# A change to a kernel

A Trainium2 kernel in raw Bass. Each change is traced through the code before it is run; then its result is given, and at the end why.

## The inputs

From the reference program:

~~~python
D_MODEL = 1024
BATCH = 1
SEQ = 256
DEPTH = 1
CHUNK = 64
N_META = 16
Q_BLOCK = 128
EPS = 1e-6
GLA_HEADS = 4
GLA_DK = 64
GLA_DV = 128
GLA_GATE_RANK = 16
GLA_TAU = 16.0
GLA_QK = GLA_HEADS * GLA_DK
GLA_VW = GLA_HEADS * GLA_DV
MLA_HEADS = 4
MLA_Q_RANK = 256
MLA_KV_RANK = 128
MLA_NOPE = 128
MLA_ROPE = 64
MLA_V = 128
MLA_OUT = MLA_HEADS * MLA_V
ROPE_BASE = 10000.0
D_MIX = GLA_VW + MLA_OUT
IN_WIDTHS = (GLA_QK, GLA_QK, GLA_VW, GLA_VW, GLA_GATE_RANK, MLA_Q_RANK, MLA_KV_RANK, MLA_ROPE)
D_IN = sum(IN_WIDTHS)
N_GROUPS = 8
EXPERTS_PER_GROUP = 8
N_EXPERTS = N_GROUPS * EXPERTS_PER_GROUP
TOP_K = 2
D_EXPERT = 512
MOE_BLOCK = 128
DEPTH_2 = 2
N_MEM = 256
N_MIXERS = 2
D_MIX_2 = D_MODEL
XA_HEADS = 4
XA_HEAD_DIM = D_MODEL // 16
D_XA = XA_HEADS * XA_HEAD_DIM
D_TOK = D_MIX_2 - D_XA
CONV_WIDTH = 3
ML_HEADS = 4
ML_HEAD_DIM = D_TOK // ML_HEADS
ML_CHUNK = 64
QK_CONV_WIDTH = 4
D_FF = 256 * int(math.ceil(8 * D_MODEL / 3 / 256))
LN_EPS = 1e-5
def setup_inputs(seed=0):
    out = dict(first_inputs(seed))
    for name, value in second_inputs(seed + 1).items():
        if name != "x":
            out[name + "_2"] = value
    return out
def setup_inputs(seed=0):
    import zlib
    import numpy as np
    out = dict(_drawn_inputs(seed))
    spreads = {}
    factors = {'gla_out_norm': 17.936,
     'mla_q_norm': 5.203,
     'mla_kv_norm': 6.314,
     'router_group_b': 33.719,
     'router_expert_b': 21.985,
     'head_norm_g_2': 29.938,
     'gla_b_a': 3.688,
     'ffn_norm': 7.242}
    for name, (base, spread) in spreads.items():
        noise = np.random.default_rng([zlib.crc32(name.encode()), seed]).standard_normal(out[name].shape)
        drawn = base * np.exp(spread * noise) if base else spread * noise
        out[name] = __import__('jax').numpy.asarray(drawn.astype(out[name].dtype))
    for name, factor in factors.items():
        out[name] = (out[name] * factor).astype(out[name].dtype)
    return out
~~~

## The kernel

This version passes the check below. Parts that the changes do not touch are left out, as marked.

~~~python
import numpy as np
from contextlib import ExitStack
import concourse.bass as bass
from concourse import mybir
F32 = mybir.dt.float32
I32 = mybir.dt.int32
ALU = mybir.AluOpType
ACT = mybir.ActivationFunctionType
AX = mybir.AxisListType
P = 128
D = 1024
KD = D // P
S = 256
TT = S // P
META = 16
L = S + META
# ... lines 17 to 21 left out
GH, DK, DV = 4, 64, 128
RANK, TAU = 16, 16.0
# ... lines 24 to 28 left out
NG, EG, NE, DE = 8, 8, 64, 512
# ... lines 30 to 37 left out
SLOTS = 8
XCHUNKS = 3 * NE
XH, XD = 4, 64
NM = 256
# ... lines 42 to 85 left out
V_ROUTE = counts("h0", "h1", "u0", "u1", "ut0", "ut1", "gexp", "dexp", "hot", "cmp", "table")
class Front:
    def __init__(self, K, M, E, Y):
        self.K, self.M, self.E, self.Y, self.nc, self.ps, self.dram = K, M, E, Y, K.nc, K.ps, K.dram
        sem = K.sem
        self.ld = {n: sem("f_ld_" + n) for n in ("x0", "x1", "small", "params", "a", "lat", "k", "q", "v", "r", "out", "mem", "kv")}
        self.made, self.shown, self.masked = sem("f_made"), sem("f_shown"), sem("f_masked")
        self.turned, self.proj, self.gla, self.mla, self.mem, self.route = (
            sem("f_" + n) for n in ("turned", "proj", "gla", "mla", "mem", "route"))
        self.a_norm, self.a_proj, self.a_gla, self.a_mla, self.a_mem, self.a_route = (
            sem("f_a_" + n) for n in ("norm", "proj", "gla", "mla", "mem", "route"))
        self.v_u, self.v_ut, self.v_gla, self.v_mla, self.v_route = (sem("f_v_" + n) for n in ("u", "ut", "gla", "mla", "route"))
    def sync(self, sp):
        K, M, Y, ld, dram = self.K, self.M, self.Y, self.ld, self.dram
        w_in = dram["w_in"][0].rearrange("(k p) n -> p k n", p=P)
        wqb = dram["mla_w_qb"][0].rearrange("(k p) (h n) -> k p h n", p=P, h=MH)
        def params(dst, src):
            sp.dma_start(dst, src).then_inc(ld["params"], 16)
        for t in range(TT):
            sp.dma_start(K.h[:, t, :], dram["x"][0, t * P:(t + 1) * P, :]).then_inc(ld[f"x{t}"], 16)
        sp.dma_start(M.Wa[:, :, 0:ROPE], w_in[:, :, C_KR:C_KR + ROPE]).then_inc(ld["a"], 16)
        sp.dma_start(M.Wa[:, :, ROPE:ROPE + RANK], w_in[:, :, C_A:C_A + RANK]).then_inc(ld["a"], 16)
        sp.dma_start(M.Wlat[:, :, :], w_in[:, :, C_QL:C_QL + QR + KVR]).then_inc(ld["lat"], 16)
        sp.dma_start(M.Wk[:, :, :], w_in[:, :, C_K:C_K + GH * DK]).then_inc(ld["k"], 16)
        sp.dma_start(M.Wq[:, :, :], w_in[:, :, C_Q:C_Q + GH * DK]).then_inc(ld["q"], 16)
        sp.dma_start(M.Wv[:, :, :], w_in[:, :, C_V:C_V + GH * DV]).then_inc(ld["v"], 16)
# ... lines 112 to 118 left out
        for half in range(2):
            lo = half * ROPE
            for dst, src in ((slice(META, L), slice(0, S)), (slice(0, META), slice(S, L))):
                params(M.cos[lo:lo + ROPE, dst], dram["rope_cos"][:, src])
                params(M.sin[lo:lo + HR, dst], dram["rope_sin"][HR:ROPE, src])
                params(M.sin[lo + HR:lo + ROPE, dst], dram["rope_sin"][0:HR, src])
        sp.dma_start(M.Wr[:, :, :], w_in[:, :, C_R:C_R + GH * DV]).then_inc(ld["r"], 16)
# ... lines 126 to 129 left out
        params(M.fng[:, :], dram["ffn_norm"][0].rearrange("(p k) -> p k", k=KD))
        sp.wait_ge(self.turned, 4)
        sp.dma_start(Y.mem[:, :, :], dram["mem_2"][0].rearrange("(t p) d -> p t d", p=P)).then_inc(ld["mem"], 16)
        sp.dma_start(K.wout[:, :, :], dram["w_out"][0].rearrange("(k p) n -> p k n", p=P)).then_inc(ld["out"], 16)
# ... lines 134 to 150 stand in the diff
        uS = M.uT
        us = M.uT[:, :, META:L]
        def group(o, lhs, rhs):
            for k in range(KD):
                i = pe.matmul(o, lhs(k), rhs(k), start=(k == 0), stop=(k == KD - 1))
            return i
# ... lines 157 to 167 left out
        pe.wait_ge(ld["a"], 32)
        pe.wait_ge(self.v_ut, 5)
        group(ps[0:ROPE + RANK, 5, 0:L], lambda k: M.Wa[:, k, :], lambda k: uS[:, k, :]).then_inc(self.proj, 1)
        pe.wait_ge(ld["lat"], 16)
        group(ps[:, 6, 0:L], lambda k: M.Wlat[:, k, QR:QR + KVR], lambda k: uS[:, k, :]).then_inc(self.proj, 1)
        for m in range(2):
            i = group(ps[:, 7, m * S:(m + 1) * S], lambda k: M.Wlat[:, k, m * P:(m + 1) * P], lambda k: us[:, k, :])
        i.then_inc(self.proj, 1)
        pe.wait_ge(ld["small"], 112)
# ... lines 177 to 180 left out
        pe.wait_ge(ld["k"], 16)
        for pair in range(2):
            group(ps[:, 2 + pair, 0:L], lambda k: M.Wk[:, k, pair * P:(pair + 1) * P], lambda k: uS[:, k, :]).then_inc(self.proj, 1)
# ... lines 184 to 190 left out
        pe.wait_ge(ld["q"], 16)
# ... lines 192 to 195 left out
        pe.wait_ge(ld["v"], 16)
        group(ps[:, 1, :], lambda k: us[:, k, 0:P], lambda k: M.Wv[:, k, :]).then_inc(self.proj, 1)
        pe.wait_ge(ld["params"], 16 * N_PARAMS)
# ... lines 199 to 204 left out
        group(ps[:, 2, :], lambda k: us[:, k, P:S], lambda k: M.Wv[:, k, :]).then_inc(self.proj, 1)
# ... lines 206 to 244 left out
        pe.wait_ge(ld["mem"], 16)
        for t in range(TT):
            pe.wait_ge(self.a_mla, A_MLA["qn"] if t == 0 else A_MLA["vv"])
            for k in range(KD):
                i = pe.transpose(ps[:, 4 + 2 * t + k // 4, (k % 4) * P:(k % 4 + 1) * P], Y.mem[:, t, k * P:(k + 1) * P], K.ident[:, :])
            i.then_inc(self.mem, 1)
        pe.wait_ge(ld["r"], 16)
        for n in range(2):
            pe.wait_ge(self.a_mem, 2)
            for hh in (2 * n, 2 * n + 1):
                i = group(ps[:, 4 + n, (hh % 2) * S:(hh % 2 + 1) * S], lambda k: M.Wr[:, k, hh * P:(hh + 1) * P], lambda k: us[:, k, :])
            i.then_inc(self.proj, 1)
        pe.wait_ge(self.a_gla, A_GLA["kem"])
        for n, (b, lo) in enumerate(((3, 0), (3, S), (0, 0), (0, S))):
            for hh in range(GH):
                pair, par = divmod(hh, 2)
                o = ps[64 * par:64 * (par + 1), b, lo + pair * P:lo + (pair + 1) * P]
                cols = slice(pair * P + 64 * par, pair * P + 64 * (par + 1))
# ... lines 263 to 276 left out
                if hh % 2:
                    i.then_inc(self.mla, 1)
        pe.wait_ge(self.a_mem, 4)
        scores(0, lambda hh: (6 + hh // 2, (hh % 2) * S), META + P)
# ... lines 281 to 296 stand in the diff
            for hh in range(GH):
                pair, par = divmod(hh, 2)
                o = lambda a, z: ps[:, 3 * (hh // 2), (hh % 2) * S + a:(hh % 2) * S + z]
                pe.matmul(o(t * P, (t + 1) * P), M.v[:, t, hh * DV:(hh + 1) * DV], M.att[:, t, hh, :], start=True, stop=False)
                for c in (2 * t, 2 * t + 1):
                    i = pe.matmul(o(c * CH, (c + 1) * CH), M.st[:, c, pair, :], M.qz[:, pair, par, c * CH:(c + 1) * CH],
# ... lines 303 to 327 left out
        pe.wait_ge(ld["out"], 16)
# ... lines 329 to 334 left out
        pe.wait_ge(self.a_mla, A_MLA["y"])
        for t in range(TT):
            for n in range(2):
                for k in range(4, KD):
# ... lines 339 to 369 stand in the diff
        pe.matmul(ps[0:1, 7, 0:OVER_QUADS * QUAD], K.ones[0:NE, 0:1], M.cmp[:, :], start=True, stop=True).then_inc(self.route, 1)
    def scalar(self, a):
        K, M, Y, ps, ld, dram = self.K, self.M, self.Y, self.ps, self.ld, self.dram
        def copy(dst, src, sem, **kw):
            a.activation(dst, src, ACT.Copy, **kw).then_inc(sem, 1)
        two = lambda b, n: ps[:, b:b + 2, 0:n]
        for dst, src in ((M.hM[:, :], dram["meta_tokens"]), (M.mixg[:, :], dram["mix_norm"][0].rearrange("(k p) -> p k", p=P)),
# ... lines 377 to 380 left out
            a.dma_start(dst, src, allow_slow_non_contiguous=True).then_inc(ld["small"], 16)
# ... lines 382 to 386 left out
        for t in range(TT):
            a.wait_ge(ld[f"x{t}"], 16)
            K.ac(a, a.activation(M.junk[:, :], K.h[:, t, :], ACT.Square, scale=D ** -0.5, accum_out=M.ss[:, t:t + 1]))
            inverse_root(M.rs[:, t:t + 1], M.ss[:, t:t + 1], P).then_inc(self.a_norm, 1)
        a.wait_ge(ld["small"], 112)
        K.ac(a, a.activation(M.junk[0:META, :], M.hM[:, :], ACT.Square, scale=D ** -0.5, accum_out=M.ssM[:, :]))
# ... lines 393 to 396 left out
        a.wait_ge(self.proj, PROJ["kv"])
# ... lines 398 to 434 left out
        for half in range(2):
            r = slice(64 * half, 64 * (half + 1))
            copy(M.ke_t[r, :, half, :], ps[r, 3, :].rearrange("p (t n) -> p t n", t=TT), self.a_gla)
# ... lines 438 to 441 left out
        for t in range(TT):
            a.wait_ge(self.mem, t + 1)
            for b in range(2):
                copy(Y.memT[:, 4 * b:4 * b + 4, t * P:(t + 1) * P], ps[:, 4 + 2 * t + b, :].rearrange("p (k n) -> p k n", k=4), self.a_mem)
# ... lines 446 to 449 left out
        for qt in range(TT):
            for hh in range(MH):
# ... lines 452 to 454 left out
                src = ps[:, 6 + hh // 2, (hh % 2) * S:(hh % 2) * S + META + P] if qt == 0 else ps[:, (1, 2, 4, 5)[hh], 0:L]
                a.activation(M.sc[:, n, 0:src.shape[1]], src, ACT.Exp, bias=M.mx[:, n:n + 1], scale=SCALE,
# ... lines 457 to 466 left out
        copy(M.pTb[:, :, :], ps[:, 2, :].rearrange("p (h t) -> p h t", h=MH), self.a_mla)
        copy(M.pTm[:, :, P:S], ps[0:META, 4, :].rearrange("p (h t) -> p h t", h=MH), self.a_mla)
        for n in range(2):
            a.wait_ge(self.gla, GLA["on0"] + n)
# ... lines 471 to 497 stand in the diff
        G8 = lambda ap, n: ap.unsqueeze(2).broadcast_to([P, TT, n])
        natural = lambda t, b: ps[:, 2 * t + b, :].rearrange("p (k n) -> p k n", k=4)
        v.memset(K.ones4[:, :], 1.0)
        v.memset(K.eps[:, 1:2], LN_EPS)
# ... lines 502 to 529 left out
        v.wait_ge(ld["params"], 16 * N_PARAMS)
# ... lines 531 to 550 left out
        for par in range(2):
# ... lines 552 to 595 left out
        for t in range(TT):
            v.wait_ge(self.route, ROUTE["h0"] + t)
            v.tensor_tensor(K.h[:, t, :], K.h[:, t, :], ps[:, 4 + 2 * t:6 + 2 * t, :].rearrange("p b n -> p (b n)"),
                            ALU.add).then_inc(self.v_route, 1)
        for t in range(TT):
            v.wait_ge(self.a_route, t + 1)
            v.tensor_scalar(K.u[:, t, :].rearrange("p (k n) -> p k n", k=KD), K.h[:, t, :].rearrange("p (n k) -> p k n", k=KD),
                            M.rs[:, t:t + 1], None, ALU.mult).then_inc(self.v_route, 1)
        for t in range(TT):
# ... lines 605 to 609 left out
            i.then_inc(self.v_route, 1)
# ... lines 611 to 615 left out
        v.tensor_tensor(M.ge8[:, :, :], gl, G8(M.t0[:, :], NG), ALU.subtract).then_inc(self.v_route, 1)
# ... lines 617 to 630 left out
        v.tensor_tensor(M.ee[:, :], M.m2[:, :], M.m1[:, :], ALU.subtract).then_inc(self.v_route, 1)
# ... lines 632 to 636 left out
        v.tensor_tensor(M.hot[:, :, :], M.x1[:, :, :], M.x2[:, :, :], ALU.add).then_inc(self.v_route, 1)
# ... lines 638 to 662 left out
    def bounds(self, v):
        K, M, ps = self.K, self.M, self.ps
# ... lines 665 to 668 left out
        v.tensor_scalar(M.cmp[:, :], K.iota[0:NE, 0:OVER_QUADS * QUAD], M.ecol[:, 0:1], None, ALU.is_ge).then_inc(self.v_route, 1)
    def table(self, v):
        K, M, ps = self.K, self.M, self.ps
        v.wait_ge(self.route, ROUTE["be"])
        v.tensor_scalar(K.table[:, 0:OVER_QUADS * QUAD], ps[0:1, 7, 0:OVER_QUADS * QUAD], float(NE - 1), None, ALU.min)
        v.tensor_copy(K.table[:, OVER_QUADS * QUAD:OVER_QUADS * QUAD + 1], M.ends[0:1, NE - 1:NE]).then_inc(self.v_route, 1)
    def gpsimd(self, g):
        K, M = self.K, self.M
# ... lines 677 to 693 left out
        K.pc(g, g.affine_select(out=K.earlier[:, :], in_=K.ones[:, :], compare_op=ALU.is_gt, fill=0.0, base=0, pattern=[[1, P]],
                                channel_multiplier=-1))
# ... lines 696 to 720 left out
class Experts:
    def __init__(self, K, E, N, X, front):
        sem = K.sem
        self.front = front
        self.K, self.E, self.N, self.X, self.nc, self.ps = K, E, N, X, K.nc, K.ps
        self.spent = sem("e_spent")
        (self.select, self.x_mm, self.x_out, self.mix_mm, self.mix_out, self.gate_out, self.hid, self.h_mm, self.h_out, self.y_out,
         self.c_mm, self.summed) = (sem("e_" + n) for n in ("select", "x_mm", "x_out", "mix_mm", "mix_out", "gate_out", "hid", "h_mm",
                                                            "h_out", "y_out", "c_mm", "summed"))
        self.ld_ln, self.ln_mm, self.ln_out, self.ld_rows = sem("e_ld_ln"), sem("e_ln_mm"), sem("e_ln_out"), sem("e_ld_rows")
        self.o_arrived = [sem("o_arrived0"), sem("o_arrived1")]
        (self.o_gate_mm, self.o_up_mm, self.o_done, self.o_select, self.o_x_mm, self.o_x_out, self.o_mix_out, self.o_gate, self.o_hid,
         self.o_h_mm, self.o_h_out, self.o_y, self.o_c_mm, self.o_chain, self.o_reuse, self.o_summed) = (
            sem("o_" + n) for n in ("gate_mm", "up_mm", "done", "select", "x_mm", "x_out", "mix_out", "gate", "hid", "h_mm", "h_out",
                                    "y", "c_mm", "chain", "reuse", "summed"))
    def over(self, eng):
        n = OVER_QUADS * QUAD
        eng.wait_ge(self.front.v_route, V_ROUTE["table"])
        return eng.value_load(self.K.table[0:1, n:n + 1], min_val=0, max_val=OVER_BLOCKS)
    def sync(self, sp):
        K, E = self.K, self.E
        src = [K.dram["expert_w_" + kind][0].rearrange("e (p k) n -> e p (k n)", p=P) for kind in ("gate", "up", "down")]
# ... lines 743 to 759 left out
    def tensor(self, pe):
        K, E, N, ps = self.K, self.E, self.N, self.ps
# ... lines 762 to 771 left out
        def into(b, slot0, x):
            for k in range(KD):
                for j in range(QUAD):
                    i = pe.matmul(ps[SLOT * j:SLOT * (j + 1), b, :], E.xT[:, x, k, SLOT * j:SLOT * (j + 1)],
                                  E.W[:, slot0 + j, k * DE:(k + 1) * DE], start=(k == 0), stop=(k == KD - 1))
            return i
        def out_of(slot0):
            for f in range(4):
                for c in range(2):
                    for j in range(QUAD):
                        i = pe.matmul(ps[SLOT * j:SLOT * (j + 1), 2 + c, :], E.hT[:, f, SLOT * j:SLOT * (j + 1)],
                                      E.W[:, slot0 + j, f * D + c * 512:f * D + (c + 1) * 512], start=(f == 0), stop=(f == 3))
            return i
        def turn_hid():
            for f in range(4):
                i = pe.transpose(ps[:, 0, f * P:(f + 1) * P], E.hid[:, f::4], K.ident[:, :])
            return i
        def combine(x, t):
            for c in range(2):
                i = pe.matmul(ps[:, 6 - 2 * t + c, :], E.mixT[:, x, t, :], E.y[:, c * 512:(c + 1) * 512], start=True, stop=True)
            return i
        def pick(q):
# ... lines 794 to 797 left out
            if q:
                pe.wait_ge(self.mix_out, q)
# ... lines 800 to 803 left out
        pick(0)
        self.front.blocks(pe)
        for q in range(QUADS):
            at = 3 * QUAD * q
            pe.wait_ge(self.x_out, 2 * q + 2)
            if q == 0:
                pe.wait_ge(self.mix_out, 1)
            wait_four(at)
# ... lines 812 to 817 stand in the diff
                pe.transpose(ps[:, 7, 0:104], N.lnr[:, :], K.ident[0:104, 0:104])
                pe.transpose(ps[:, 7, 104:170], N.cqr[:, :], K.ident[0:66, 0:66]).then_inc(self.ln_mm, 1)
            wait_four(at + QUAD)
            into(1, (at + QUAD) % SLOTS, q % 2).then_inc(self.spent, QUAD)
            pe.wait_ge(self.hid, q + 1)
            turn_hid().then_inc(self.h_mm, 1)
            pe.wait_ge(self.h_out, q + 1)
            wait_four(at + 2 * QUAD)
            out_of((at + 2 * QUAD) % SLOTS).then_inc(self.spent, QUAD)
            if q == 0:
# ... lines 828 to 833 stand in the diff
            combine(q % 2, 1).then_inc(self.c_mm, 1)
            if q == OVER_AT - 1:
                x = q % 2
                used = self.over(pe)
# ... lines 838 to 855 left out
    def scalar(self, a):
        K, E, N, ps, dram = self.K, self.E, self.N, self.ps, self.K.dram
        def mix_copy(x):
            return a.activation(E.mixT[:, x, :, :], ps[:, 6, 0:TT * P].rearrange("p (t n) -> p t n", t=TT), ACT.Copy)
        def mix_out(q):
            a.wait_ge(self.mix_mm, q + 1)
            mix_copy(q % 2).then_inc(self.mix_out, 1)
        a.dma_start(N.lnr[0:8, :], dram["final_norm"].rearrange("(k p) -> k p", p=P)).then_inc(self.ld_ln, 16)
        a.dma_start(N.lnr[8:56, :], dram["ln_g_2"].rearrange("l i (k p) -> (l i k) p", p=P)).then_inc(self.ld_ln, 16)
        a.dma_start(N.lnr[56:104, :], dram["ln_b_2"].rearrange("l i (k p) -> (l i k) p", p=P)).then_inc(self.ld_ln, 16)
        a.dma_start(N.cqr[0:18, :], dram["conv_w_2"][0].rearrange("j (i p) -> (j i) p", p=P)).then_inc(self.ld_ln, 16)
        a.dma_start(N.cqr[18:66, :], dram["qk_conv_w_2"][0].rearrange("j (i p) -> (j i) p", p=P)).then_inc(self.ld_ln, 16)
        mix_out(0)
        for q in range(QUADS):
            at = 3 * QUAD * q
            a.wait_ge(self.spent, at + QUAD)
# ... lines 872 to 878 stand in the diff
                a.activation(N.lnT[:, :], ps[:, 7, 0:170], ACT.Copy).then_inc(self.ln_out, 1)
            a.wait_ge(self.h_mm, q + 1)
            a.activation(E.hT[:, :, :], ps[:, 0, :].rearrange("p (f n) -> p f n", f=4), ACT.Copy).then_inc(self.h_out, 1)
            if q == QUADS - 1:
                a.activation(N.warm[:, :], K.eps[:, 3:4], ACT.Sqrt)
            a.wait_ge(self.spent, at + 3 * QUAD)
            a.activation(E.y[:, :], ps[:, 2:4, :].rearrange("p b n -> p (b n)"), ACT.Copy).then_inc(self.y_out, 1)
            if q == OVER_AT - 1:
                x = q % 2
                used = self.over(a)
                with a.Fori(0, OVER_QUADS) as o:
                    with a.If(used > o * QUAD):
# ... lines 891 to 895 left out
                        a.activation(E.hT[:, :, :], ps[:, 0, :].rearrange("p (f n) -> p f n", f=4), ACT.Copy).then_inc(self.o_h_out, 1)
                        a.wait_ge(self.o_done, o + 1)
                        a.wait_ge(self.o_mix_out, o + 1)
                        a.activation(E.y[:, :], ps[:, 2:4, :].rearrange("p b n -> p (b n)"), ACT.Copy).then_inc(self.o_y, 1)
    def vector(self, v):
        K, E, N, ps = self.K, self.E, self.N, self.ps
        def hots(slot):
            for t in range(TT):
                for n in range(2):
                    v.tensor_scalar(E.one[:, n, t, :], K.iota[:, :], slot(n, t), K.gate[:, n, t:t + 1], ALU.is_equal, ALU.mult)
                    i = v.tensor_scalar(E.one[:, 2 + n, t, :], K.iota[:, :], slot(n, t), None, ALU.is_equal)
            return i
        def blend():
            v.tensor_tensor(E.mix[:, :, :], E.one[:, 0, :, :], E.one[:, 1, :, :], ALU.add)
            return v.tensor_tensor(E.pick[:, :, :], E.one[:, 2, :, :], E.one[:, 3, :, :], ALU.add)
        def gathered(x, b):
            return v.tensor_tensor(E.xT[:, x, 4 * b:4 * b + 4, :], ps[:, 4 + b, :].rearrange("p (k n) -> p k n", k=4),
# ... lines 913 to 929 left out
        for q in range(QUADS):
# ... lines 931 to 935 left out
            v.tensor_tensor(E.hid[:, :], E.act[:, :], ps[:, 1, :], ALU.mult).then_inc(self.hid, 1)
# ... lines 937 to 941 left out
            if q == OVER_AT - 1:
                x = q % 2
                used = self.over(v)
                with v.Fori(0, OVER_QUADS) as o:
                    with v.If(used > o * QUAD):
# ... lines 947 to 956 left out
                        v.tensor_tensor(E.hid[:, :], E.act[:, :], ps[:, 1, :], ALU.mult).then_inc(self.o_hid, 1)
# ... lines 958 to 981 left out
def whole(K, M, E, N, X, Y, out):
    nc, ps, sem, dram, h = K.nc, K.ps, K.sem, K.dram, K.h
# ... lines 984 to 992 left out
    front = Front(K, M, E, Y)
# ... lines 994 to 1004 left out
    E, QE = CW - 1, QW - 1
# ... lines 1006 to 1017 left out
    with nc.Block() as block:
        @block.sync
        def _(sp):
            def load(i, dst, src):
# ... lines 1022 to 1025 left out
                sp.dma_start(dst, src).then_inc(arrived[i % RING], 16)
# ... lines 1027 to 1055 left out
        def _(pe):
# ... lines 1057 to 1144 left out
            def group(i, bank):
                wait_chunk(pe, i)
                for f2 in range(2):
                    for k in range(KD):
                        mm = pe.matmul(ps[:, bank, f2 * S:(f2 + 1) * S], w8(i)[:, k, f2 * P:(f2 + 1) * P], N.xT[:, k, :],
                                       start=(k == 0), stop=(k == KD - 1))
                mm.then_inc(s["spent"], 1)
# ... lines 1152 to 1223 left out
            def lstm():
# ... lines 1225 to 1270 left out
                PART = [(0, 1, 0), (2, 1, 64), (3, 4, 0), (5, 4, 64)]
# ... lines 1272 to 1274 left out
                for st in range(TT):
                    for hh in range(HH):
                        o = ps[:, 4 + hh // 2, (hh % 2) * S:(hh % 2 + 1) * S] if st == 0 else ps[:, 6, hh * P:(hh + 1) * P]
                        A, B, lo = PART[hh]
# ... lines 1279 to 1321 left out
        def _(a):
# ... lines 1323 to 1334 left out
            def spread(j, t):
                a.wait_ge(s["turned"], 4 * j + 2 * t + 2)
                for k in range(4):
                    src = ps[:, 2 * t + 1, k * P:(k + 1) * P]
# ... lines 1339 to 1346 left out
            def ffn(n, j, first=False):
# ... lines 1348 to 1352 left out
                def keep(c):
                    base = 4 if c % 2 == 0 else 0
                    a.wait_ge(s["lone"], NFC * n + c + 1)
                    a.activation(N.p1[:, c % 2, :, :], ps[:, base, 0:FC].rearrange("p (w t) -> p w t", w=2), ACT.Copy).then_inc(s["kept"], 1)
                keep(0)
                keep(1)
                for c in range(NFC):
                    a.wait_ge(s["post"], NFC * n + c + 1)
                    if c >= 2:
                        a.wait_ge(s["hid"], NFC * n + c - 1)
# ... lines 1363 to 1368 left out
                a.activation(N.pd[:, :], ps[:, DB[1], :], ACT.Copy).then_inc(s["kept"], 1)
# ... lines 1370 to 1376 left out
            def p_out(q):
                a.wait_ge(q["xt_mm"], 1)
                a.activation(X.xpT[:, :, :, :].rearrange("p n m t -> p (n m t)"), ps[:, 4:8, :].rearrange("p b n -> p (b n)"),
                             ACT.Copy).then_inc(q["xt_out"], 1)
            def conv():
                def gate(g):
                    a.wait_ge(s["spent"], AT_CONV + 2 * g + 2)
                    a.activation(X.cg[:, 2 * g:2 * g + 2, :], ps[:, (1 + 2 * g) % 4, :].rearrange("p (j t) -> p j t", j=2),
                                 ACT.Copy).then_inc(cs["gate"], 1)
# ... lines 1386 to 1393 left out
            def lstm():
# ... lines 1395 to 1406 left out
                for n, i in enumerate((1, 4, 7, 10)):
                    a.activation(X.qkh[:, n, :], X.cv[64:128, i, :], ACT.Copy).then_inc(ls["silu"], 1)
# ... lines 1409 to 1423 left out
            for t in range(TT):
                a.wait_ge(moe.summed, TT * (QUADS - 1) + t + 1)
                K.ac(a, a.activation(N.junk[:, :], h[:, t, :], ACT.Square, accum_out=N.ss[:, t:t + 1]))
                a.activation(N.root[:, t:t + 1], N.ss[:, t:t + 1], ACT.Sqrt, bias=K.eps[:, 0:1], scale=1.0 / D).then_inc(s["sumsq"], 1)
# ... lines 1428 to 1436 left out
        def _(v):
# ... lines 1438 to 1454 left out
            def spread(j, t):
                v.wait_ge(s["turned"], 4 * j + 2 * t + 1)
                for k in range(4):
                    src = ps[:, 2 * t, k * P:(k + 1) * P]
# ... lines 1459 to 1483 left out
            def merged(n, j, scale, last):
# ... lines 1485 to 1491 left out
                v.wait_ge(s["kept"], (NFC + 1) * (n + 1))
# ... lines 1493 to 1567 left out
            def ffn(n, j, again=False):
                at = AT_FFN[n]
                def post(cc):
# ... lines 1571 to 1573 left out
                    if cc >= 2:
                        v.wait_ge(s["act"], NFC * n + cc - 1)
                        v.wait_ge(s["hid"], NFC * n + cc - 1)
# ... lines 1577 to 1580 left out
                    v.wait_ge(s["kept"], (NFC + 1) * n + cc + 1)
                    one = N.p1[:, cc % 2, :, :]
# ... lines 1583 to 1592 left out
                def hidden(cc):
                    v.wait_ge(s["act"], NFC * n + cc + 1)
                    v.tensor_tensor(N.hT[:, cc, :, :], N.act[:, cc % 2, :, :], N.cb[:, cc % 2, :, 1, :], ALU.mult).then_inc(s["hid"], 1)
                def hidden_sums(cc):
                    v.wait_ge(s["hid"], NFC * n + cc + 1)
# ... lines 1598 to 1628 left out
            def queries(q, bank, at):
                v.wait_ge(s["spent"], at + 1)
                src = ps[:, bank, :].rearrange("p (j t) -> p j t", j=2)
                v.tensor_copy(X.qx[:, 0::2, :], src[0:64, :, :]).then_inc(q["qx"], 1)
                v.tensor_copy(X.qx[:, 1::2, :], src[64:128, :, :]).then_inc(q["qx"], 1)
# ... lines 1634 to 1643 left out
            def turned_out(q):
                v.wait_ge(q["xy_mm"], 1)
                v.tensor_copy(X.mixT[:, 6:8, :], ps[:, 5, :].rearrange("p (m t) -> p m t", m=2)).then_inc(q["xy_out"], 1)
# ... lines 1647 to 1676 left out
            def lstm():
# ... lines 1678 to 1702 left out
                def values(n):
                    v.wait_ge(s["spent"], at + 8 + n)
                    for t in range(TT):
                        lo = n * FC
                        while lo < (n + 1) * FC:
                            hh, off = divmod(lo, HD)
                            m = min(HD - off, (n + 1) * FC - lo)
                            i = v.tensor_copy(X.va[:, t, hh, off:off + m], ps[:, n, t * FC + lo - n * FC:t * FC + lo - n * FC + m])
                            lo += m
                    i.then_inc(ls["va"], 1)
# ... lines 1713 to 1800 left out
def place(nc, into, prefix, at, end, **shapes):
    for name, (shape, dt) in shapes.items():
        into.tiles[name] = nc.alloc_sbuf_tensor_at(prefix + name, list(shape), dt, offset=at)
        at += -(-int(np.prod(shape[1:])) * 4 // 32) * 32
        assert at <= end, (name, at - end)
    return at
def f(*shape):
    return (shape, F32)
def network(nc, dram, out):
    K = Kit()
    K.nc, K.dram = nc, dram
    with ExitStack() as ctx:
        K.sem = lambda name: ctx.enter_context(nc.semaphore(name))
        K.vc, K.ac, K.pc = Chain(K.sem("v_chain")), Chain(K.sem("a_chain")), Chain(K.sem("p_chain"))
        K.ps = ctx.enter_context(nc.psum_tensor("banks", [P, 8, 512], F32))
# ... lines 1816 to 1818 left out
        end = base + size
        c0 = place(nc, K, "c_", base, end, ident=f(P, P), ones=f(P, P), earlier=f(P, P), iota=f(P, P), iota_i=((P, P), I32), eps=f(P, 4),
                   iotaq=f(P, QUADS), h=f(P, TT, D), ones4=f(HH, S))
        c1 = place(nc, K, "c_", c0, end, memk=f(64, 2, XH, NM))
        at = place(nc, K, "c_", c1, end, memv=f(P, 2, TT, XH * XD))
        N, E, M, X, Y = Kit(), Kit(), Kit(), Kit(), Kit()
        at = place(nc, N, "n_", at, end, lnT=f(P, 170), stats=f(P, TT, 2, 6), mv=f(P, TT, 2), root=f(P, TT), ss=f(P, TT), warm=f(P, 1))
        at = place(nc, K, "k_", at, end, gate=f(P, 2, TT), slot=f(P, 2, TT), slotq=f(P, QUADS, 2 * TT),
                   table=((1, OVER_QUADS * QUAD + 1), I32))
        work = place(nc, E, "e_", at, end, fng=f(P, KD))
        A = end - SLOTS * 16384
        T = [A + n * 16384 for n in range(SLOTS)]
        place(nc, E, "e_", A, end, W=f(P, SLOTS, 4 * D))
        place(nc, X, "x_", A, T[4], ring=f(P, RING, KD * FC))
        low = place(nc, K, "k_", work, A, u=f(P, TT, D))
        E.arrived = [K.sem(f"e_arrived{n}") for n in range(SLOTS)]
        M.fng = E.fng
        place(nc, M, "p_", T[0], T[1], Wk=f(P, KD, GH * DK), Wq=f(P, KD, GH * DK))
        place(nc, M, "p_", T[1], T[2], Wa=f(P, KD, ROPE + RANK), Wlat=f(P, KD, QR + KVR))
        place(nc, M, "p_", T[2], T[3], Wv=f(P, KD, GH * DV))
        place(nc, M, "p_", T[3], T[4], Wr=f(P, KD, GH * DV))
        place(nc, K, "k_", T[4], T[6], wout=f(P, KD, D))
        place(nc, M, "p_", T[6], end, hM=f(META, D), uM=f(META, D), uT=f(P, KD, L), qT=f(P, 2, S), kT=f(P, 2, L), gx=f(P, 2, L), ge=f(P, 2, L),
              gl=f(P, 2, L), gb=f(P, 2, L), keep=f(P, 2, L))
        place(nc, M, "q_", T[0], T[1], kn=f(P, MH, L), qn=f(P, MH, S), qr=f(P, 2, S), vv=f(P, TT, MH * MV))
# ... lines 1844 to 1850 stand in the diff
        place(nc, M, "p_", c1, c1 + 4096, sqkv=f(P, L), krS=f(ROPE, L), rt=f(ROPE, L))
        w0 = place(nc, M, "w_", low, A, v=f(P, TT, GH * DV), qz=f(P, 2, 2, S))
        w1 = place(nc, M, "w_", w0, A, wqn=f(P, 2, MH, NOPE))
        w2 = place(nc, M, "w_", w1, A, vM=f(P, GH * DV), kem=f(P, 2, 4, 2 * META))
        w3 = place(nc, M, "w_", w2, A, wqr=f(P, 2, MH, ROPE), wqs=f(P, 2, MH, ROPE), wkvb=f(P, 1024), cos=f(P, L), sin=f(P, L), qlT=f(P, 2, S),
                   kvT=f(P, L))
        w4 = place(nc, M, "w_", w3, A, wr=f(P, KD, NG + NE), br=f(P, NG + NE))
        k0 = max(w4, low + 31 * 1024)
        w4 = place(nc, M, "w_", k0, A, ke=f(P, 2, L), krz=f(P, 2, L))
        w5 = place(nc, M, "w_", w4, A, wa2=f(RANK, GH * DK), late=f(1, P), inv128=f(P, P), inv256=f(P, P),
# ... lines 1861 to 1866 stand in the diff
        place(nc, M, "q_", k0, w4, junk2=f(P, D))
        place(nc, M, "p_", w5, A, rtq=f(P, 2, S))
        place(nc, M, "r_", w2, w3, lg=f(P, TT, NG + NE), t0=f(P, TT), t1=f(P, TT), ge8=f(P, TT, NG), tmp8=f(P, TT, EG),
              gh=f(P, TT, NG), gp=f(P, TT), e64=f(P, TT, NE), sel=f(P, TT, EG), m1=f(P, TT), m2=f(P, TT), h1=f(P, TT, EG),
              h2=f(P, TT, EG), ee=f(P, TT), x1=f(P, TT, NE), x2=f(P, TT, NE), hot=f(P, TT, NE), cnt=f(P, NE),
# ... lines 1872 to 1880 stand in the diff
        place(nc, X, "x_", n1, A - 4096, mixT=f(P, KD, S), qx=f(XD, XH, S), xo=f(P, TT, XH * XD),
              og=f(P, TT, TOK), room=f(P, 3, 512), xmx=f(P, TT * XH), xsum=f(P, TT * XH), wgate=f(P, KD, 2 * HH), bg=f(HH, 2), hg=f(P, TOK), fx=f(HH, S), fe=f(HH, S),
              ar=f(HH, S), Mr=f(HH, S), em=f(HH, S), col=f(P, 16), den=f(P, TT * HH, 1), hst=f(P, 8, 6), hmv=f(P, 8, 2), hrs=f(P, 8))
        place(nc, X, "x_", n1, A - 4096, act=f(P, 2, 4, P), cb=f(P, 2, 4, 2, P), us=f(P, 3, 2, P), xs=f(P, 4, 4, P), p1=f(P, 2, 2, P))
        place(nc, X, "x_", n1 + 4096, A - 4096, ud=f(P, 3, 512), pd=f(P, 512))
        place(nc, X, "x_", T[4], end, sums=f(P, SUMS, 4, 512), hT=f(P, NFC, 4, P), hs=f(P, 4, 4, P))
        place(nc, X, "x_", T[4], end, xp=f(P, TT * XH, NM), xpT=f(P, TT * XH, 2, P), pad=f(P, 12, S + QW - 1), cv=f(P, 12, S),
              qkh=f(64, 4, S), rowsel=f(HH, HH, P), wt=f(P, TT, HH, S), va=f(P, TT, HH, HD + 1))
        N.xT, N.b, N.act, N.hT, N.cb, N.us, N.xs, N.ud, N.sums, N.hs, N.p1, N.pd = X.xT, X.b, X.act, X.hT, X.cb, X.us, X.xs, X.ud, X.sums, X.hs, X.p1, X.pd
        X.hh = X.pad[:, :, :].rearrange("p i t -> p (i t)")[:, 0:TT * TOK].rearrange("p (t n) -> p t n", t=TT)
        X.cg = X.wt[:, :, :, :].rearrange("p a b t -> p (a b) t")[:, 0:6, :]
        N.junk = X.xp[:, 0:4, :].rearrange("p n m -> p (n m)")
        whole(K, M, E, N, X, Y, out)
_INS = ['x', 'meta_tokens', 'mix_norm', 'w_in', 'gla_w_a2', 'gla_b_a', 'gla_out_norm', 'mla_q_norm', 'mla_w_qb',
        'mla_kv_norm', 'mla_w_kvb', 'w_out', 'ffn_norm', 'router_group_w', 'router_group_b', 'router_expert_w',
        'router_expert_b', 'expert_w_gate', 'expert_w_up', 'expert_w_down', 'final_norm', 'mem_2', 'ln_g_2', 'ln_b_2',
        'ffn_w_gate_2', 'ffn_w_up_2', 'ffn_w_down_2', 'w_kv_mem_2', 'w_out_2', 'w_in_conv_2', 'conv_w_2', 'w_in_mlstm_2',
# ... lines 1898 to 1904 left out
def kernel(**inputs):
# ... lines 1906 to 1910 left out
    dram = {name: nc.dram_tensor("in_" + name, a.shape, mybir.dt.from_np(a.dtype), kind="ExternalInput").ap()
            for name, a in arrays.items()}
    out = nc.dram_tensor("out_x", (S, D), F32, kind="ExternalOutput").ap()
# ... lines 1914 to 1916 left out
~~~

## The check

Each version is built for the chip and then run in the instruction-level simulator with its race detector on. The run must end, and the outputs must be finite and agree with the reference within bounds. A version can fail by a data race, a semaphore race, a deadlock, NaN or inf, wrong values, a read of memory that it has not written, or a refusal by the build. The simulator fills memory that was never written with NaN and refuses most reads of bytes that still belong to an earlier tile. The race detector takes semaphore waits and drains, with what follows from them, as order. Queue order serves between TensorE's matmuls and transposes, except in the row-tile case below; on another engine it does not order a compute instruction's write after an earlier compute instruction's read, whatever the distance. It also counts as data races, when nothing orders them, two engines on one PSUM bank and 32-partition quadrant, reads included; two matmuls from different row tiles of one tiling mode into one bank and quadrant; and two Pool instructions in which different Q7 cores both read or both write the same 16 partitions, the cores being counted from each operand's start partition. A wait on an engine's compute instruction covers its earlier compute instructions. Most reads of SBUF or PSUM bytes last written under another tensor's name are refused, padding included.

## Change 1, to the kernel above

~~~diff
--- before.py
+++ after.py
@@ -134,17 +134,21 @@
         sp.wait_ge(self.proj, PROJ["r"])
         sp.wait_ge(self.v_gla, V_GLA["ke"])
         sp.wait_ge(self.a_gla, A_GLA["dec"])
-        for l in range(2):
-            sp.dma_start(Y.wkv[:, l, :, :], dram["w_kv_mem_2"][l].rearrange("(k p) n -> p k n", p=P)).then_inc(ld["kv"], 16)
+        wkv = [dram["w_kv_mem_2"][l].rearrange("(k p) n -> p k n", p=P) for l in range(2)]
+        sp.dma_start(Y.wkv0[:, :, :], wkv[0]).then_inc(ld["kv"], 16)
+        sp.dma_start(Y.wk10[:, :, :], wkv[1][:, :, 0:P]).then_inc(ld["kv"], 16)
         for c in range(SLOTS):
             if c == 0:
                 sp.wait_ge(self.mla, MLA["o"])
             if c == 3:
                 sp.wait_ge(self.route, ROUTE["h1"])
             if c == 6:
+                sp.wait_ge(self.v_route, V_ROUTE["gexp"])
+                sp.dma_start(Y.wk11[:, :, :], wkv[1][:, :, P:256]).then_inc(ld["kv"], 16)
+                sp.dma_start(Y.wv1[:, :, :], wkv[1][:, :, 256:512]).then_inc(ld["kv"], 16)
                 sp.wait_ge(self.mem, 6)
             if c == 7:
-                sp.wait_ge(self.mem, 10)
+                sp.wait_ge(self.mem, 7)
             sp.dma_start(self.E.W[:, c, :], expert_chunk(K, c)).then_inc(self.E.arrived[c], 16)
     def tensor(self, pe):
         K, M, Y, ps, ld = self.K, self.M, self.Y, self.ps, self.ld
@@ -281,16 +285,13 @@
         pe.wait_ge(self.a_gla, A_GLA["att"])
         pe.wait_ge(self.a_gla, A_GLA["r"])
         scores(1, lambda hh: ((1, 2, 4, 5)[hh], 0), L)
-        def half(n):
-            l, kind, x = n // 4, (n // 2) % 2, n % 2
-            b = n // 2
-            if n % 4 == 0:
+        def keys(x):
+            if x == 0:
                 pe.wait_ge(ld["kv"], 32)
-            if kind == 0:
-                i = group(ps[:, b, x * NM:(x + 1) * NM], lambda k: Y.wkv[:, l, k, x * P:(x + 1) * P], lambda k: Y.memT[:, k, :])
-            else:
-                i = group(ps[:, b, x * 256:(x + 1) * 256], lambda k: Y.memT[:, k, x * P:(x + 1) * P], lambda k: Y.wkv[:, l, k, 256:512])
-            i.then_inc(self.mem, 1)
+            group(ps[:, 0, x * NM:(x + 1) * NM], lambda k: Y.wkv0[:, k, x * P:(x + 1) * P], lambda k: Y.memT[:, k, :]).then_inc(self.mem, 1)
+        def values(x):
+            group(ps[:, 1, x * 256:(x + 1) * 256], lambda k: Y.memT[:, k, x * P:(x + 1) * P], lambda k: Y.wkv0[:, k, 256:512])\
+                .then_inc(self.mem, 1)
         pe.wait_ge(self.masked, 2)
         pe.wait_ge(self.v_gla, V_GLA["st3"])
         for t in range(TT):
@@ -339,31 +340,39 @@
                     i = pe.matmul(ps[:, 4 + 2 * t + n, :], M.yT[:, k, t * P:(t + 1) * P], K.wout[:, k, n * 512:(n + 1) * 512],
                                   start=False, stop=(k == KD - 1))
             i.then_inc(self.route, 1)
-        half(0)
-        half(1)
+        keys(0)
         for t in range(TT):
             pe.wait_ge(self.v_route, V_ROUTE["u0"] + t)
             for k in range(KD):
                 i = pe.transpose(ps[:, 4 + 2 * t + k // 4, (k % 4) * P:(k % 4 + 1) * P], K.u[:, t, k * P:(k + 1) * P], K.ident[:, :])
             i.then_inc(self.route, 1)
-            if t == 0:
-                half(2)
+        keys(1)
         for t in range(TT):
             pe.wait_ge(self.v_route, V_ROUTE["ut0"] + t)
             for k in range(KD):
                 i = pe.matmul(ps[:, 4 + 2 * t, 0:NG + NE], M.rT[:, k, t * P:(t + 1) * P], M.wr[:, k, :], start=(k == 0), stop=(k == KD - 1))
         i.then_inc(self.route, 1)
-        half(3)
-        half(4)
-        half(5)
+        values(0)
         pe.wait_ge(self.v_route, V_ROUTE["hot"])
         pe.matmul(ps[:, 5, 0:NE], K.earlier[:, :], M.hot[:, 0, :], start=True, stop=True)
         pe.matmul(ps[:, 5, NE:2 * NE], K.earlier[:, :], M.hot[:, 1, :], start=True, stop=False)
         pe.matmul(ps[:, 5, NE:2 * NE], K.ones[:, :], M.hot[:, 0, :], start=False, stop=True)
         pe.matmul(ps[:, 5, 2 * NE:3 * NE], K.ones[:, :], M.hot[:, 0, :], start=True, stop=False)
         pe.matmul(ps[:, 5, 2 * NE:3 * NE], K.ones[:, :], M.hot[:, 1, :], start=False, stop=True).then_inc(self.route, 1)
-        half(6)
-        half(7)
+        values(1)
+        group(ps[:, 2, 0:NM], lambda k: Y.wk10[:, k, :], lambda k: Y.memT[:, k, :]).then_inc(self.mem, 1)
+    def late_memory(self, pe, q):
+        Y, ps = self.Y, self.ps
+        if q == 1:
+            pe.wait_ge(self.ld["kv"], 64)
+            for k in range(KD):
+                i = pe.matmul(ps[:, 7, 0:NM], Y.wk11[:, k, :], Y.memT[:, k, :], start=(k == 0), stop=(k == KD - 1))
+        else:
+            for x in range(2):
+                for k in range(KD):
+                    i = pe.matmul(ps[:, 7, x * 256:(x + 1) * 256], Y.memT[:, k, x * P:(x + 1) * P], Y.wv1[:, k, :],
+                                  start=(k == 0), stop=(k == KD - 1))
+        i.then_inc(self.mem, 1)
     def blocks(self, pe):
         K, M, ps = self.K, self.M, self.ps
         pe.wait_ge(self.v_route, V_ROUTE["cmp"])
@@ -471,27 +480,31 @@
             inverse_root(M.rinv[:, 2 * n:2 * n + 2, :], ps[:, 5 + n, :].rearrange("p (h t) -> p h t", h=2), P).then_inc(self.a_gla, 1)
         a.wait_ge(self.mla, MLA["o"])
         copy(M.yT[:, 4:8, :], ps[:, 1:3, :].rearrange("p b (h t) -> p (b h) t", h=2), self.a_mla)
-        def kept(n):
-            l, kind = divmod(n, 2)
-            a.wait_ge(self.mem, 2 + 2 * n + 2)
-            if kind == 0:
-                src = ps[:, n, :].rearrange("p (m t) -> p m t", m=2)
-                a.activation(K.memk[:, l, 0::2, :], src[0:64], ACT.Copy)
-                a.activation(K.memk[:, l, 1::2, :], src[64:128], ACT.Copy)
-            else:
-                a.activation(K.memv[:, l, :, :], ps[:, n, :].rearrange("p (t n) -> p t n", t=TT), ACT.Copy)
         for t in range(TT):
             a.wait_ge(self.v_route, V_ROUTE["h0"] + t)
             K.ac(a, a.activation(M.junk2[:, :], K.h[:, t, :], ACT.Square, scale=D ** -0.5, accum_out=M.ss[:, t:t + 1]))
             inverse_root(M.rs[:, t:t + 1], M.ss[:, t:t + 1], P).then_inc(self.a_route, 1)
-        kept(0)
+        a.wait_ge(self.mem, 4)
+        for par in range(2):
+            a.activation(K.memk[:, 0, par::2, :], ps[64 * par:64 * (par + 1), 0, :].rearrange("p (m t) -> p m t", m=2), ACT.Copy)
         a.wait_ge(self.v_route, V_ROUTE["gexp"])
         a.activation(M.ge8[:, :, :], M.ge8[:, :, :], ACT.Exp).then_inc(self.a_route, 1)
         a.wait_ge(self.v_route, V_ROUTE["dexp"])
         a.activation(M.ee[:, :], M.ee[:, :], ACT.Exp).then_inc(self.a_route, 1)
-        kept(1)
-        kept(2)
-        kept(3)
+        a.wait_ge(self.mem, 6)
+        a.activation(K.memv[:, 0, :, :], ps[:, 1, :].rearrange("p (t n) -> p t n", t=TT), ACT.Copy)
+        a.wait_ge(self.mem, 7)
+        for par in range(2):
+            a.activation(K.memk[:, 1, par, :], ps[64 * par:64 * (par + 1), 2, 0:NM], ACT.Copy)
+    def late_memory_out(self, a, q):
+        K, ps = self.K, self.ps
+        a.wait_ge(self.mem, 7 + q)
+        if q == 1:
+            a.activation(K.memk[:, 1, 2, :], ps[0:64, 7, 0:NM], ACT.Copy)
+            i = a.activation(K.memk[:, 1, 3, :], ps[64:128, 7, 0:NM], ACT.Copy)
+        else:
+            i = a.activation(K.memv[:, 1, :, :], ps[:, 7, :].rearrange("p (t n) -> p t n", t=TT), ACT.Copy)
+        i.then_inc(self.a_mem, 1)
     def vector(self, v):
         K, M, ps, ld = self.K, self.M, self.ps, self.ld
         c = lambda i: K.vc(v, i)
@@ -812,6 +825,8 @@
             into(0, at % SLOTS, q % 2).then_inc(self.spent, QUAD)
             if q < QUADS - 1:
                 pick(q + 1)
+            if q in (1, 2):
+                self.front.late_memory(pe, q)
             if q == 0:
                 pe.wait_ge(self.ld_ln, 80)
                 pe.wait_ge(self.front.v_route, V_ROUTE["table"])
@@ -828,6 +843,8 @@
                 pe.wait_ge(self.ln_out, 1)
             pe.wait_ge(self.y_out, q + 1)
             pe.wait_ge(self.mix_out, min(q + 2, QUADS))
+            if q in (1, 2):
+                pe.wait_ge(self.front.a_mem, 4 + q)
             combine(q % 2, 0).then_inc(self.c_mm, 1)
             if q < QUADS - 1:
                 pe.wait_ge(self.x_out, 2 * q + 4)
@@ -872,7 +889,9 @@
             a.activation(E.act[:, :], ps[:, 0, :], ACT.Silu).then_inc(self.gate_out, 1)
             if q < QUADS - 1:
                 mix_out(q + 1)
-            if q == 1:
+            if q in (1, 2):
+                self.front.late_memory_out(a, q)
+            if q == 3:
                 a.dma_start(N.g[:, :], dram["final_norm"].partition_broadcast(P)).then_inc(self.ld_rows, 16)
             if q == 0:
                 a.wait_ge(self.ln_mm, 1)
@@ -1844,7 +1863,8 @@
         place(nc, M, "q_", T[1], T[2], sc=f(P, TT * MH, L), ke_t=f(P, TT, 2, S), kem_t=f(P, S), vvM=f(META, MH * MV))
         place(nc, M, "q_", T[2], T[3], pTa=f(P, MH, S), pTb=f(P, MH, P), pTm=f(META, MH, S), att=f(P, TT, GH, P))
         place(nc, M, "q_", T[3], T[4], sq=f(P, GH, S), rinv=f(P, GH, S), yT=f(P, KD, S))
-        place(nc, Y, "y_", T[6], end, wkv=f(P, 2, KD, 512))
+        place(nc, Y, "y_", T[6], T[7], wkv0=f(P, KD, 512))
+        place(nc, Y, "y_", T[7], end, wk10=f(P, KD, P))
         place(nc, Y, "y_", work, low, mem=f(P, TT, D))
         place(nc, M, "q_", work, low, st=f(P, NCH, 2, DV))
         place(nc, M, "p_", c0, c1, junk=f(P, D), sqql=f(P, 2, S), alT=f(RANK, L))
@@ -1861,6 +1881,7 @@
                    mixg=f(P, KD), ba=f(P, 2), gg=f(P, GH), qg=f(P, 2), kvg=f(P, 1), ss=f(P, TT), rs=f(P, TT), ssM=f(META, 1), rsM=f(META, 1),
                    dec=f(P, 2, NCH + 1), mx=f(P, TT * MH), rsum=f(P, TT * MH), warm=f(P, 1))
         place(nc, Y, "y_", w5, A, memT=f(P, KD, NM))
+        place(nc, Y, "y_", w5 - 12288, w5, wk11=f(P, KD, P), wv1=f(P, KD, 256))
         place(nc, M, "q_", low, w0, rT=f(P, KD, S))
         place(nc, M, "q_", w0, w1, rg=f(P, GH, S))
         place(nc, M, "p_", k0, w4, rk=f(P, L), rq=f(P, S))
@@ -1872,9 +1893,10 @@
               gtm=f(P, NE, RANKS - 1), nb=f(P, NE), ends=f(P, NE), ecol=f(NE, 1), cmp=f(NE, OVER_QUADS * QUAD), pos=f(P, TT, NE),
               i8=f(P, TT, EG), i8i=((P, TT, EG), I32), i32=f(P, NE, RANKS), i32i=((P, NE, RANKS), I32), e32i=((P, NE), I32),
               e32=f(P, NE), off=f(P, NE))
-        n1 = place(nc, N, "n_", low, A, lnr=f(104, P), cqr=f(66, P))
-        n1 = place(nc, E, "e_", n1, A, one=f(P, 4, TT, P), pick=f(P, TT, P), mix=f(P, TT, P), mixT=f(P, 2, TT, P), act=f(P, DE),
-                   xT=f(P, 2, KD, P), hid=f(P, DE), hT=f(P, 4, P), y=f(P, D))
+        n1 = place(nc, E, "e_", low, A, one=f(P, 4, TT, P), pick=f(P, TT, P), mix=f(P, TT, P), mixT=f(P, 2, TT, P), act=f(P, DE),
+                   xT=f(P, 2, KD, P), hid=f(P, DE), hT=f(P, 4, P))
+        place(nc, N, "n_", n1, A, lnr=f(104, P), cqr=f(66, P))
+        n1 = place(nc, E, "e_", n1, w5 - 12288, y=f(P, D))
         place(nc, N, "n_", A - 4096, A, g=f(P, D))
         n1 = place(nc, X, "x_", low, A, b=f(P, D))
         place(nc, X, "x_", work, low, xT=f(P, KD, S))
~~~

### Trace

1. Hunks in order.
 - Front.sync: `Y.wkv` is split into `wkv0`, `wk10`, `wk11` and `wv1` on `ld["kv"]`. The last two wait for `gexp`, and chunk 7 waits `mem` 7.
 - Front.tensor: `half` becomes `keys` (bank 0), `values` (bank 1), a bank 2 group, and `late_memory` (bank 7).
 - Front.scalar: `kept` is replaced by copies after `mem` 4, 6 and 7, plus `late_memory_out`, which increments `a_mem`.
 - Experts: late calls at q = 1 and 2, waits `a_mem` 4+q, and the `N.g` load moves to q = 3.
 - Placement: `wkv0` at T[6], `wk10` at T[7], `wk11` and `wv1` at w5-12288. `lnr` and `cqr` move from `low` to behind `E.hT`, sharing bytes with `E.y`.

2. Counts of `mem`. Transposes give 2, keys(0) 3, keys(1) 4, values(0) 5, values(1) 6, the bank 2 group 7, late q=1 8 and late q=2 9. The scalar waits are 4, 6, 7, then `7 + q` = 8 and 9. Chunk 6 overwrites T[6] after 6, the last `wkv0` read. Chunk 7 waits 7, the last `wk10` read. All agree.

3. Counts of `a_mem`. Four memT copies, then 5 and 6. The tensor waits `4 + q` = 5 and 6 stand before `combine(q % 2, 0)`, which writes banks 6 and 7. So the late copy has left bank 7 first.

4. Can `ld["kv"]` >= 32 be met by the later DMAs? They follow `V_ROUTE["gexp"]`, which needs the logits. The tensor queue makes those after keys(0), where `pe.wait_ge(ld["kv"], 32)` stands. So only the first two DMAs serve it; 64 needs all four.

5. Offsets from `low`, in bytes. `v` 4096 and `qz` 4096 give w0 = 8192. `wqn` gives w1 = 12288. `vM` 2048 and `kem` 1024 give w2 = 15360. `wqr` 2048, `wqs` 2048, `wkvb` 4096, `cos` 1088, `sin` 1088, `qlT` 2048 and `kvT` 1088 give w3 = 28864. `wr` 2304 and `br` 288 reach 31456, so k0 = 31744. `ke` and `krz` at 2176 each give 36096. The next group is 1024 + 3*512 + 9*32 + 64 + 3*32 = 3008, so w5 = 39104. Then w5-12288 = 26816, with `wk11` in 26816..30912 and `wv1` in 30912..39104.

6. Is anything live under `wk11` and `wv1` after `gexp`? `wr` is read by the logits matmul, which vector has waited for. `junk2`, `ss` and `rs` end before the `u` steps. `br` belongs to the logits bias in omitted lines, presumably before `ge8`. What of the `r_` tiles placed from 15360?

7. Sum of `r_`, relative to w2.
 - `lg` 576, `t0` and `t1` 64, `ge8`, `tmp8` and `gh` 192, `gp` 32, `e64` 512, `sel` 64, `m1` and `m2` 64, `h1` and `h2` 128, `ee` 32, `x1`, `x2` and `hot` 1536, `cnt` 256: 3456.
 - RANKS is not printed. SLOT is 32, since QUAD slots fill 128 partitions, and 256 tokens can land on one expert, so 8 ranks are the natural value. `gtm` then ends at 5248, `nb` 5504, `ends` 5760, `ecol` 5792.
 - With 16 overflow slots `cmp` ends at 5856, `pos` 6368, `i8` 6432, `i8i` 6496, `i32` 8544, `i32i` 10592, and the last three 11360.
 `wk11` begins at 11456 relative, so 96 bytes remain. That clears.

8. The E tiles: `one` 4096, `pick` 1024, `mix` 1024, `mixT` 2048, `act` 2048, `xT` 8192, `hid` 2048, `hT` 2048. So n1 = low+22528. `y` ends at 26624, below 26816. `lnr` is 22528..23040 and `cqr` 23040..23552. Against `y`: the scalar engine waits `ln_mm` 1 before writing `E.y` at q = 0, so that alias holds.

9. Who else owns 22528..23552? Relative to w2 it is 7168..8192, inside `i32` at 6496..8544. Before the change `lnr` and `cqr` sat at low..low+1024, on `rT`, whose last read is the logits matmul. Now they sit on routing scratch.

10. What orders the new DMAs? Experts.scalar issues `a.dma_start(N.lnr[0:8, :], ...)` and the rest with no wait of its own. The last waits before it on that engine are `V_ROUTE["dexp"]`, `mem` 6 and `mem` 7. `mem` 7 shows that the tensor engine passed `V_ROUTE["hot"]` and finished the count matmuls; it shows nothing of vector work after `hot`.

11. Is `i32` read after `hot`? Its shape (P, NE, RANKS) pairs with `gtm` (P, NE, RANKS-1), the thresholds compared with `cnt`. `cnt` comes from bank 5 columns 2*NE:3*NE, written by the matmuls behind the wait for `hot`. The reading vector lines (638 to 662) are left out, yet a comparison with the counts cannot precede them. So vector's read of `i32` and the DMA writes both follow the count matmuls, with no edge between them. Only vector's later `cmp` or `table` increment would close it, and scalar has waited for neither.

12. Would different constants save it? A somewhat smaller RANKS shifts the 1024 bytes into the `i32` / `i32i` boundary, leaving part of `i32` covered. A slightly larger `cmp` still leaves `i32` there. The overlap does not hang on an exact value near 8.

13. Which symptom first? After the counts the tensor engine still runs values(1) and the bank 2 group, 16 matmuls, before `mem` 7; then a DMA takes about 2 µs by the Trainium skill's DMA page. Vector has probably read `i32` by then, so the values may stay right and no foreign bytes be met. The accesses are nevertheless unordered: a write after a read on another processor.

14. Remaining places. At q = 1 bank 7 is written after `pick(2)`; the summed waits there are in omitted lines, and banks 6 and 7 are written together by the combine. `memT` at w5 survives until q = 2, and `N.g` is loaded at q = 3, after the scalar wait on `mem` 9. Partition-split copies of 64 are legal. `into(0)` and `into(1)` follow scalar's bank 0 and 1 reads through `mix_out` 1.

15. Weighing. Semaphore counts, weight slots and `wk11`/`wv1` hold. The moved `lnr`/`cqr` DMA falls on `M.i32` while vector's block counting may read it, with no wait between. The forecast is a data race there, resting on the omitted reader of `i32`.

Verdict before the run: it fails with a data race (chance of passing: 17 in 100).

### Result

The version failed with a data race.

~~~text
RaceCondition: Single-core race (core 0)
WRITE(n_lnr_197) without proper synchronization with prior op READ(r_i32_184) which is DVE instruction #105, but this WRITE is only synchronized with DVE instructions through #97. The current op is SDMA packets on HWDGE queue of Activation (qActDynamicHW) engines 0,1,2,3,4,5,6,7 (#7 on engine 0).
Prior Instruction I-8873 : DVE TensorTensor wait:S[v_chain]>=46 out=[dt.float32@r_gtm_176_set:[[448, 128], [1, 448]]] in=[dt.float32@r_cnt_175_set:[[64, 128], [1, 64], [0, 7]], dt.float32@r_i32_184_set+1:[[512, 128], [8, 64], [1, 7]]] op=AluOpType.is_gt  update:S[v_chain]++1
Current Instruction I-8085 : ACT DMACopy out=[dt.float32@n_lnr_197_set:[[128, 8], [1, 128]]] in=[dt.float32@in_final_norm_set:[[128, 8], [1, 128]]] queue=qActDynamicHW mode=Copy oob_is_err=True cce_op=AluOpType.bypass single_packet=False ant_dge_precooked=True  update:S[e_ld_ln]+=16
~~~

## Trying a fix

Steps 9 to 11 found it: `n_lnr` is written over `r_i32` with DVE known through #97, while the `r_gtm` compare is #105. The first DMA needs a vector count after that compare; `V_ROUTE["cmp"]` supplies it, and queue order covers `cqr`.

~~~diff
--- before.py
+++ after.py
@@ -878,4 +878,5 @@
             a.wait_ge(self.mix_mm, q + 1)
             mix_copy(q % 2).then_inc(self.mix_out, 1)
+        a.wait_ge(self.front.v_route, V_ROUTE["cmp"])
         a.dma_start(N.lnr[0:8, :], dram["final_norm"].rearrange("(k p) -> k p", p=P)).then_inc(self.ld_ln, 16)
         a.dma_start(N.lnr[8:56, :], dram["ln_g_2"].rearrange("l i (k p) -> (l i k) p", p=P)).then_inc(self.ld_ln, 16)
~~~

The `cmp` increment likely follows the `gtm` compare through `ends` and `ecol`, so all five loads come after the read of `i32`. The wait precedes `mix_out(0)`, but `pick(0)` and `blocks` need no `mix_out`, so a cycle is unlikely. No placement or count changes. Remaining risks are a second race under moved E tiles or in the omitted waits for bank 7. Chance of passing: 82 in 100.

The patched version passed the check.

The pass confirms that the added wait removes the race and closes no cycle; the patched version was not run on a chip. It cures the fault. That `cmp` follows the compare rested on left-out vector lines. It gives up letting the five loads and `mix_out(0)` run before vector's `cmp`. Waiting for `V_ROUTE["table"]` there would likely serve too.

## Why change 1 failed

The deciding rule comes from the check's description: only waits, drains and what follows from them order engines, and a wait on an engine's compute instruction covers its earlier compute instructions. Before the change the pair lay on `rT`, whose last reader, the logits matmul, precedes `gexp`. The Trainium skill's overview calls unsynchronised access to one memory a real hazard, so a chip could compare against overwritten bytes; not run.

The trace in hindsight. The trace's forecast was right, and step 11 decided it. The byte sums in steps 5, 7, 8 and 9 recount correctly.

Two side claims are wrong. Step 11 says that "only vector's later `cmp` or `table` increment would close it"; any vector increment after the compare would do, waited for directly or through another engine. Step 6 says "`junk2`, `ss` and `rs` end before the `u` steps", but the `u` step itself reads `M.rs[:, t:t + 1]`. That read still precedes `gexp`, so neither changes the forecast.

Step 7's 8 ranks were an inference, now settled by the message's strides; its 16 overflow slots stay unprinted. Step 11 inferred left-out vector lines, and the message confirms the read. Step 6's "presumably" about `br` and step 14's bank 7 waits also rested on left-out lines; the patched version's pass supports both.

To carry over. When a tile is moved to a new address, list every tile that owned the new bytes and find the last reads and writes of each one, on every engine. Then check that the waits before the first write to the moved tile, direct or through another engine, cover those accesses, not merely earlier instructions of the same engines.
